# A change to a kernel

A Trainium2 kernel in raw Bass. Each change is traced through the code before it is run; then its result is given, and at the end why.

## The inputs

From the reference program:

~~~python
D_MODEL = 1024
BATCH = 1
SEQ = 1024
DEPTH = 1
DEC_BATCH = 8
DEC_SEQ = 4
PAST_LEN = 256
PAGE_SIZE = 128
SSM_WIDTH = D_MODEL // 2
SSM_GROUP_CH = 16
N_SSM_GROUPS = SSM_WIDTH // SSM_GROUP_CH
SSM_STATE = 64
HEAD_DIM = 64
HEADS_PER_GROUP = D_MODEL // 256
WINDOWS = (128, 512, 2048)
DILATIONS = (1, 4, 16)
N_ATTN_GROUPS = len(WINDOWS)
ATTN_QKV_WIDTH = N_ATTN_GROUPS * HEADS_PER_GROUP * HEAD_DIM
ATTN_OUT_WIDTH = HEADS_PER_GROUP * HEAD_DIM
IN_PROJ_WIDTH = SSM_WIDTH + 3 * ATTN_QKV_WIDTH
N_EXPERT_GROUPS = 4
EXPERTS_PER_GROUP = 8
N_EXPERTS = N_EXPERT_GROUPS * EXPERTS_PER_GROUP
TOP_K_IN_GROUP = 2
EXPERT_FF = D_MODEL // 4
RMS_EPS = 1e-6
NEG_INF = -1e30
kernel_name = "hybrid_s5_dilated_attn_hmoe_step"
~~~

The reference program's inputs, by name, type and shape:

~~~text
x_prompt: float32 [1, 1024, 1024]
x_sample: float32 [8, 4, 1024]
cache_k_w128: float32 [1, 8, 128, 4, 64]
cache_v_w128: float32 [1, 8, 128, 4, 64]
cache_k_w512: float32 [1, 8, 256, 4, 64]
cache_v_w512: float32 [1, 8, 256, 4, 64]
cache_k_w2048: float32 [1, 8, 256, 4, 64]
cache_v_w2048: float32 [1, 8, 256, 4, 64]
state_ssm_re: float32 [1, 8, 32, 64]
state_ssm_im: float32 [1, 8, 32, 64]
c_prompt: float32 [1, 1024]
c_sample: float32 [8, 1024]
w_ada: float32 [1, 1024, 6144]
b_ada: float32 [1, 6144]
g_norm_mix: float32 [1, 1024]
g_norm_ffn: float32 [1, 1024]
g_final: float32 [1024]
w_in: float32 [1, 1024, 2816]
ssm_a_re: float32 [1, 32, 64]
ssm_a_im: float32 [1, 32, 64]
ssm_b_re: float32 [1, 32, 64, 16]
ssm_b_im: float32 [1, 32, 64, 16]
ssm_c_re: float32 [1, 32, 16, 64]
ssm_c_im: float32 [1, 32, 16, 64]
ssm_log_step: float32 [1, 32]
ssm_d: float32 [1, 512]
w_glu: float32 [1, 512, 512]
w_br_ssm: float32 [1, 512, 1024]
w_br_attn: float32 [1, 256, 1024]
w_mgate: float32 [1, 1024, 2048]
b_mgate: float32 [1, 2048]
w_out: float32 [1, 1024, 1024]
w_router_grp: float32 [1, 1024, 4]
b_router_grp: float32 [1, 4]
w_router_exp: float32 [1, 1024, 32]
b_router_exp: float32 [1, 32]
w_exp_gate: float32 [1, 32, 1024, 256]
w_exp_up: float32 [1, 32, 1024, 256]
w_exp_down: float32 [1, 32, 256, 1024]
~~~

## The kernel

This version passes the check below. Parts that the changes do not touch are left out, as marked.

~~~python
import math
from contextlib import ExitStack
import numpy as np
import concourse.bass as bass
from concourse import mybir
ALU = mybir.AluOpType
ACT = mybir.ActivationFunctionType
AX = mybir.AxisListType
F32 = mybir.dt.float32
I32 = mybir.dt.int32
U32 = mybir.dt.uint32
P = 128
D = 1024
KT = D // P
SEQ = 1024
DEC_B, DEC_T = 8, 4
NS = DEC_B * DEC_T
N = SEQ + NS
TT = SEQ // P
NT = TT + 1
CH = 3
CW = N // CH
HEADS, HD = 4, 64
# ... lines 24 to 27 left out
SSM_W, SSM_G, SSM_C, SSM_S = 512, 32, 16, 64
# ... lines 29 to 39 left out
EPS = 1e-6
NEG = -1e30
RING = 4
WB = 256
def rows_of(t):
    return P if t < TT else NS
class Counted:
    def __init__(self, sem):
        self.sem, self.n = sem, 0
    def step(self, eng, ins):
        self.n += 1
        ins.then_inc(self.sem, 1)
        eng.wait_ge(self.sem, self.n)
def build(nc, I, O, scratch):
    ctx = ExitStack()
    with ctx:
        def sb(name, shape, dt=F32, stack=ctx):
            return stack.enter_context(nc.sbuf_tensor(name, shape, dt))
        front_sems = []
        def sem(name):
            if front_sems is not None:
                s = nc.alloc_semaphore(name)
                front_sems.append(s)
                return s
            return ctx.enter_context(nc.semaphore(name))
        ident = sb("ident", [P, P])
# ... lines 66 to 68 left out
        mod_t = sb("mod_t", [P, 6 * KT, 1 + DEC_B])
        prm_t = sb("prm_t", [P, 80])
        gain1 = sb("gain1", [P, KT, 1 + DEC_B])
        q_new = sb("q_new", [P, 6, NS])
        k_new = sb("k_new", [P, 6, NS])
        v_new = sb("v_new", [NS, 3 * WB])
        h_t = sb("h_t", [P, KT * N])
        ring = sb("ring", [P, RING, KT * WB])
# ... lines 77 to 80 left out
        v_rows = big[:, 12672:18816].rearrange("p (g t c) -> p g t c", g=GROUPS, t=TT)
        ht3 = h_t[:, :].rearrange("p (k n) -> p k n", k=KT)
        psum = ctx.enter_context(nc.psum_tensor("psum", [P, 8, 512], F32))
        bank = [psum[:, i, :] for i in range(8)]
        def token_cols(g, t, view):
# ... lines 86 to 90 left out
            return view[:, t:SEQ:8]
        w_in, w_ada = I["w_in"][0], I["w_ada"][0]
        ada_blk = [("ada", b) for b in range(24)]
# ... lines 94 to 96 left out
        for n, b in enumerate(in_blk):
# ... lines 98 to 101 left out
        def block_src(kind, b):
            w, c = (w_ada, b * WB) if kind == "ada" else (w_in, IN_COL[kind] + b * WB)
            return w[:, c:c + WB].rearrange("(k p) c -> p k c", p=P)
        units = [("x", t, hf) for t in range(NT) for hf in range(2)]
        first_unit, last_unit = {}, {}
        for blk in order:
            first_unit[blk] = len(units)
            kind, b = blk
            if kind in "qk":
                units += [(kind, 2 * b + c, n) for c in range(2) for n in range(CH)]
            elif kind in "uv":
# ... lines 113 to 119 stand in the diff
        s_iota = sem("iota_ready")
        s_w = [sem(f"weights{i}_loaded") for i in range(RING)]
        s_unit, s_ev = sem("unit_in_psum"), {"dve": sem("unit_copied_dve"), "act": sem("unit_copied_act")}
        s_ada, s_ac, s_adt, s_modv = (sem("ada_block_in_psum"), sem("ada_block_copied"), sem("ada_rows_turned"),
                                      sem("modulation_ready"))
# ... lines 125 to 130 stand in the diff
        s_ksl = sem("k_rows_stored")
        with ExitStack() as st:
            rows = sb("x_rows", [P, 768], stack=st)
            ada_rows = sb("ada_rows", [P, 4 * D], stack=st)
            c_rows, c_sig = ada_rows[0:1 + DEC_B, 0:D], ada_rows[0:1 + DEC_B, D:2 * D]
            quad = sb("quad", [P, 1 + DEC_B], stack=st)
            c_t = sb("c_t", [P, KT, 32], stack=st)
            p_rows = sb("p_rows", [80, P], stack=st)
            sq = sb("sq", [P, D], stack=st)
            ssq = sb("ssq", [P, NT], stack=st)
            rstd = sb("rstd", [P, NT], stack=st)
# ... lines 142 to 144 left out
            fp = sb("fp", [P, 4], stack=st)
            tmpm = sb("tmpm", [P, 256], stack=st)
            u_s = sb("u_s", [NS, SSM_W], stack=st)
            krow = sb("krow", [P, 2, WB], stack=st)
            xr = big[:, 19584 - NT * D:19584].rearrange("p (t d) -> p t d", t=NT)
            del rows
            k_jobs = [(g, t) for g in range(GROUPS) for t in range(NT)
# ... lines 152 to 158 stand in the diff
                    sp.dma_start(c_rows[0:1, :], I["c_prompt"]).then_inc(s_small, 16)
                    sp.dma_start(c_rows[1:1 + DEC_B, :], I["c_sample"]).then_inc(s_small, 16)
                    sp.dma_start(p_rows[0:48, :], I["b_ada"][0].rearrange("(r c) -> r c", c=P)).then_inc(s_small, 16)
# ... lines 162 to 167 stand in the diff
                            if old[0] == "ada":
                                sp.wait_ge(s_ada, old[1] + 1)
                            else:
# ... lines 171 to 181 stand in the diff
                    sp.dma_start(scratch["u_new"], u_s[:, :]).then_inc(s_us, 16)
                    sp.wait_ge(s_us, 16)
                @block.gpsimd
                def _(pool):
                    c = Counted(s_pool1)
                    c.step(pool, nc.gpsimd.memset(ident[:, :], 0.0))
                    nc.gpsimd.affine_select(out=ident[:, :], in_=ident[:, :], compare_op=ALU.not_equal, fill=1.0,
# ... lines 189 to 192 left out
                    for n, (g, t) in enumerate(k_jobs):
                        pool.wait_ge(s_kt_ev, n + 1)
                        if t < TT:
                            lo = t - (TT - min(WIN[g], SEQ) // P)
                            dst = O["p" + out_k[g]][0, 0].rearrange("s h d -> s (h d)")[lo * P:(lo + 1) * P, :]
                            pool.dma_start(dst, krow[:, n % 2, :]).then_inc(s_ksl, 16)
                        else:
                            dst = O["s" + out_k[g]][0].rearrange("b t h d -> (b t) (h d)")
                            pool.dma_start(dst, krow[0:NS, n % 2, :]).then_inc(s_ksl, 16)
                        pool.wait_ge(s_ksl, 16 * (n + 1))
                @block.tensor
                def _(pe):
                    pe.wait_ge(s_id, 1)
                    pe.wait_ge(s_small, 96)
                    pe.wait_ge(s_silu, 1)
                    for k in range(KT):
                        nc.tensor.transpose(bank[0][:, 16 * k:16 * k + 9], c_rows[:, k * P:(k + 1) * P],
                                            ident[0:9, 0:9])
                    nc.tensor.transpose(bank[0][:, 256:336], p_rows[:, :], ident[0:80, 0:80]).then_inc(s_ct, 1)
                    pe.wait_ge(s_cv, 2)
# ... lines 213 to 251 stand in the diff
                            for e0 in range(last_unit[("k", 2)] - 2, last_unit[("k", 2)]):
                                pe.wait_ge(s_ev[owner[e0]], evac_count(e0))
                        else:
                            pe.wait_ge(s_kt_ev, m0)
                        r = rows_of(t)
                        for c in range(2):
                            m = nc.tensor.transpose(bank[6][0:r, c * P:(c + 1) * P],
                                                    k_t[:, 2 * g + c, t * P:t * P + r], ident[:, :])
                        m.then_inc(s_kt, 1)
                    for n in range(8, len(order)):
                        kind, b = order[n]
                        if kind == "ada":
                            ada(n, b)
                            continue
                        pe.wait_ge(s_w[n % RING], 16 * (n // RING + 1))
                        w = ring[:, n % RING, :].rearrange("p (k c) -> p k c", k=KT)
                        if kind in "qk":
                            for c in range(2):
# ... lines 270 to 275 stand in the diff
                                                             start=(k == 0), stop=(k == KT - 1))
                                        if k == KT - 1:
                                            m.then_inc(s_unit, 1)
                                e += CH
                        else:
                            for t in range(NT):
                                if e in job_at:
                                    turn_k(job_at[e])
                                bank_free(e)
                                for k in range(KT):
                                    if t == TT:
                                        lhs = ht3[:, k, SEQ:N]
                                    elif kind == "u":
                                        lhs = ht3[:, k, t:SEQ:L]
                                    else:
                                        lhs = token_cols(b, t, ht3[:, k, :])
                                    m = nc.tensor.matmul(bank[e % NB][0:rows_of(t), 0:WB], lhs, w[:, k, :],
                                                         start=(k == 0), stop=(k == KT - 1))
# ... lines 294 to 300 stand in the diff
                    s = s_ev[owner[e]]
                    dve = owner[e] == "dve"
                    def copy(dst, view):
                        if dve:
                            return nc.vector.tensor_copy(dst, view)
                        return nc.scalar.activation(dst, view, ACT.Copy)
                    if kind in "qk":
                        dst = q_t if kind == "q" else k_t
                        copy(dst[:, a, b * CW:(b + 1) * CW], src[:, 0:CW]).then_inc(s, 1)
                    elif kind == "u":
                        if b == TT:
                            copy(u_s[:, a * WB:(a + 1) * WB], src[0:NS, 0:WB]).then_inc(s, 1)
                        else:
                            copy(u_rows[:, 16 * a:16 * a + 16, b, :],
                                 src[:, 0:WB].rearrange("p (g c) -> p g c", c=SSM_C)).then_inc(s, 1)
                    elif b == TT:
                        copy(v_new[:, a * WB:(a + 1) * WB], src[0:NS, 0:WB]).then_inc(s, 1)
                    else:
                        copy(v_rows[:, a, b, :], src[:, 0:WB]).then_inc(s, 1)
                @block.scalar
                def _(act):
                    c = Counted(s_act1)
# ... lines 323 to 352 stand in the diff
                def _(dve):
                    c = Counted(s_dve1)
                    V = nc.vector
                    c.step(dve, V.memset(ssq[:, :], 1.0))
                    c.step(dve, V.memset(c_t[:, :, :], 0.0))
                    dve.wait_ge(s_id, 1)
                    c.step(dve, V.tensor_tensor(quad[:, :], ident[:, 0:9], ident[:, 32:41], ALU.add))
                    for i in (64, 96):
                        c.step(dve, V.tensor_tensor(quad[:, :], quad[:, :], ident[:, i:i + 9], ALU.add))
                    dve.wait_ge(s_sig, 1)
                    V.tensor_tensor(c_rows[:, :], c_rows[:, :], c_sig[:, :], ALU.mult).then_inc(s_silu, 1)
                    dve.wait_ge(s_ct, 1)
                    V.tensor_copy(c_t[:, :, 0:9], bank[0][:, 0:P].rearrange("p (k c) -> p k c", c=16)[:, :, 0:9]).then_inc(s_cv, 1)
                    V.tensor_copy(prm_t[:, :], bank[0][:, 256:336]).then_inc(s_cv, 1)
# ... lines 367 to 394 stand in the diff
                        c.step(dve, V.tensor_copy(fp[:, 0:1], ip[:, 0:1]))
                        c.step(dve, V.tensor_scalar(ip[:, 1:2], ip[:, 0:1], 3, None, ALU.bitwise_and))
                        c.step(dve, V.tensor_copy(fp[:, 1:2], ip[:, 1:2]))
                        c.step(dve, V.tensor_scalar(ip[:, 2:3], ip[:, 0:1], 31, 2, ALU.bitwise_and, ALU.logical_shift_right))
                        c.step(dve, V.tensor_copy(fp[:, 2:3], ip[:, 2:3]))
                        c.step(dve, V.tensor_scalar(ip[:, 3:4], ip[:, 0:1], 1, None, ALU.bitwise_and))
                        c.step(dve, V.tensor_copy(fp[:, 3:4], ip[:, 3:4]))
                        for k, (a, b, o0, o1) in enumerate(((3, None, ALU.bitwise_and, None),
# ... lines 403 to 410 left out
                        def additive(dst, w):
                            c.step(dve, V.tensor_scalar(dst, tmpm[:, 0:w], -1.0, -NEG, ALU.add, ALU.mult))
# ... lines 413 to 430 left out
                    def copy_k(n):
# ... lines 432 to 434 left out
                        r = rows_of(k_jobs[n][1])
                        V.tensor_copy(krow[0:r, n % 2, :], bank[6][0:r, 0:WB]).then_inc(s_kt_ev, 1)
                    for e, u in enumerate(units):
                        if u[0] != "x" and units[e - 1][0] == "x":
                            build_masks()
                        for b in range(8, 24):
                            if first_unit[("ada", b)] == e:
# ... lines 442 to 472 stand in the diff
                        dve.wait_ge(s_ev[owner[e0]], evac_count(e0))
                    V.tensor_copy(q_new[:, :, :], q_t[:, :, SEQ:N]).then_inc(s_modv, 1)
                    V.tensor_copy(k_new[:, :, :], k_t[:, :, SEQ:N]).then_inc(s_modv, 1)
        att = [(g, t) for g in range(GROUPS) for t in range(TT)]
        has_prev = [(g == 0 and t >= 1) or (g == 1 and t >= 4) for g, t in att]
        nkb = [2 if h else 1 for h in has_prev]
        kb_before = [sum(nkb[:u]) for u in range(len(att) + 1)]
        NU = len(att)
        def place(rows, g, t):
# ... lines 482 to 485 left out
            return rows[t:SEQ:8]
        OB = 4
# ... lines 488 to 494 left out
        with ExitStack() as st:
# ... lines 496 to 499 left out
            with nc.Block() as block:
                @block.gpsimd
                def _(pool):
                    zeros = ring[:, 3, 0:D]
                    nc.gpsimd.memset(zeros, 0.0).then_inc(s_zr, 1)
                    pool.wait_ge(s_zr, 1)
                    for b in range(ROUNDS + 1, NBLK, 2):
                        pool.wait_ge(s_pv, (b - ROUNDS + 1) * NU // NBLK)
                        pool.dma_start(scratch["expert_rows"][b * P:(b + 2) * P, :].rearrange("(b p) d -> p b d", p=P),
                                       zeros.unsqueeze(1).to_broadcast([P, 2, D])).then_inc(s_zst, 16)
                    total = 0
                    for g in range(GROUPS):
                        for t in range(TT):
                            dst = O[f"pv{g}"][0, 0].rearrange("s h d -> s (h d)")
                            if g == 0:
                                if t != TT - 1:
                                    continue
                            elif g == 1:
                                if t < 4:
                                    continue
                                dst = dst.rearrange("(i r) c -> r i c", r=4)[t % 4]
                            else:
                                dst = dst.rearrange("(i r) c -> r i c", r=8)[t]
                            pool.dma_start(dst, v_rows[:, g, t, :]).then_inc(s_vst, 16)
                            total += 1
                        dst = O[f"sv{g}"][0].rearrange("b t h d -> (b t) (h d)")
                        pool.dma_start(dst, v_new[:, g * WB:(g + 1) * WB]).then_inc(s_vst, 16)
# ... lines 527 to 530 left out
                def _(pe):
                    def scores(u):
# ... lines 533 to 535 left out
                        for h in range(HEADS):
# ... lines 537 to 539 left out
                            kk = k_t[lo:lo + HD, 2 * g + k2, :]
                            if not has_prev[u]:
                                keys, w = token_cols(g, t, kk), P
                            elif g == 0:
                                keys, w = kk[:, (t - 1) * P:(t + 1) * P], 2 * P
# ... lines 545 to 610 left out
                def _(act):
                    A = nc.scalar
                    for i in range(NU + 2):
                        if i < NU:
# ... lines 615 to 618 left out
                            for s in range(HEADS):
                                h = 2 * (s % 2) + s // 2
                                m = A.activation(p_sb[:, i % 2, s, 0:w], s_sb[:, i % 2, s, 0:w], ACT.Exp,
                                                 bias=o_sb[:, i % OB, h, HD:HD + 1], scale=1.0,
                                                 accum_out=o_sb[:, i % OB, h, HD + 1:HD + 2])
                            m.then_inc(s_p, 1)
                        if 1 <= i <= NU:
                            for x in range(kb_before[i - 1], kb_before[i]):
                                if x % 2 == 0:
# ... lines 628 to 630 left out
                                    A.activation(pt_sb[:, (i - 1) % 2, x - kb_before[i - 1], :, :],
                                                 bank[4].rearrange("p (s c) -> p s c", s=HEADS), ACT.Copy).then_inc(s_pta, 1)
                        if i >= 2:
                            u = i - 2
                            act.wait_ge(s_pv, u + 1)
                            A.activation(o_sb[:, u % OB, :, 0:HD], bank[6 + u % 2][:, 0:WB].rearrange("p (h d) -> p h d", h=HEADS),
                                         ACT.Copy).then_inc(s_o, 1)
                @block.sync
                def _(sp):
                    for b in range(2):
                        sp.dma_start(ring[:, b, :].rearrange("p (k c) -> p k c", k=KT),
                                     I["w_mgate"][0][:, b * WB:(b + 1) * WB].rearrange("(k p) c -> p k c", p=P)).then_inc(s_gw[b], 16)
                    for u, (g, t) in enumerate(att):
                        sp.wait_ge(s_o, u + 1)
                        sp.wait_ge(s_p, u + 1)
                        dst = place(scratch["att_rows"].rearrange("n g h d -> n g (h d)")[:, g, :], g, t)
                        sp.dma_start(dst, o_sb[:, u % OB, :, :].rearrange("p h d -> p (h d)")).then_inc(s_st[u % OB], 16)
# ... lines 648 to 708 left out
        with ExitStack() as st:
# ... lines 710 to 735 left out
            with nc.Block() as block:
                @block.sync
                def _(sp):
                    def load_cache(src, dst, s, g):
                        rows = src[0].rearrange("n s h d -> n s (h d)")
                        if g < 2:
                            for b in range(KB[g]):
                                sp.dma_start(dst[:, :, b, :], rows[:, b * P:(b + 1) * P, :].rearrange("n s c -> s n c")).then_inc(s, 16)
# ... lines 744 to 747 left out
                    sp.dma_start(par_rows[0:16, :], I["ssm_a_re"][0].rearrange("(n r) s -> n (r s)", r=2)).then_inc(s_pl, 16)
                    sp.dma_start(par_rows[16:32, :], I["ssm_a_im"][0].rearrange("(n r) s -> n (r s)", r=2)).then_inc(s_pl, 16)
                    sp.dma_start(ls[32:48, :], I["ssm_log_step"][0].rearrange("(n r) -> n r", r=2)).then_inc(s_pl, 16)
                    for i, nm_ in enumerate(("ssm_b_re", "ssm_b_im")):
                        for r in range(2):
                            sp.dma_start(b_raw[64 * r:64 * r + 64, i, :, :],
                                         I[nm_][0].rearrange("(n r) s c -> r s n c", r=2)[r]).then_inc(s_bl, 16)
                    for i, nm_ in enumerate(("ssm_c_re", "ssm_c_im")):
                        for n in range(SP2):
                            sp.dma_start(c_rows4[16 * (n % 8):16 * (n % 8) + 16, 2 * i + n // 8, :].rearrange("c (r s) -> c r s", r=2),
                                         I[nm_][0, 2 * n:2 * n + 2].rearrange("r c s -> c r s")).then_inc(s_cl, 16)
                    for i, nm_ in enumerate(("state_ssm_re", "state_ssm_im")):
                        sp.dma_start(h_rows4[:, i, :], I[nm_][0].rearrange("b (n r) s -> (b n) (r s)", r=2)).then_inc(s_hl, 16)
                    for g in range(GROUPS):
# ... lines 762 to 767 left out
                        if g:
                            sp.wait_ge(s_or, g)
                            for h in range(HEADS):
                                sp.dma_start(scratch["att_rows"][SEQ:N, g - 1, h, :], d_sb[h * NS:(h + 1) * NS, :]).then_inc(s_ost, 16)
                    sp.wait_ge(s_or, GROUPS)
                    for h in range(HEADS):
                        sp.dma_start(scratch["att_rows"][SEQ:N, GROUPS - 1, h, :], d_sb[h * NS:(h + 1) * NS, :]).then_inc(s_ost, 16)
# ... lines 775 to 780 left out
                    sp.dma_start(merge[1][0:NS, TT - 5].rearrange("p g h d -> p (g h d)"),
                                 scratch["att_rows"][SEQ:N].rearrange("n g h d -> n (g h d)")).then_inc(s_all, 16)
# ... lines 783 to 802 left out
                def _(pe):
# ... lines 804 to 819 left out
                    T_.transpose(bank[3][:, 0:48], par_rows[:, :], ident[0:48, 0:48]).then_inc(s_pt4, 1)
# ... lines 821 to 831 left out
                    for g in range(GROUPS):
# ... lines 833 to 863 left out
                        nc.tensor.transpose(bank[0][:, DK[g]:DK[g] + NS], st_sb[0:NS, 2, :], ident[0:NS, 0:NS]).then_inc(s_sp, 1)
# ... lines 865 to 868 left out
                        nc.tensor.transpose(bank[1][0:NS, 256:256 + P], p2[:, DK[g]:DK[g] + NS], ident[:, :]).then_inc(s_ptp, 1)
# ... lines 870 to 883 left out
                        nc.tensor.transpose(bank[3][:, 256:256 + HD], o2[:, :], ident[0:HD, 0:HD]).then_inc(s_orp, 1)
# ... lines 885 to 897 left out
                def _(dve):
# ... lines 899 to 910 left out
                    V.tensor_copy(par_rows[32:48, :].rearrange("p (r s) -> p r s", r=2),
                                  ls[32:48, :].unsqueeze(2).to_broadcast([16, 2, SSM_S])).then_inc(s_dtr, 1)
# ... lines 913 to 919 left out
                    dve.sem_inc(s_a3, 1)
# ... lines 921 to 929 left out
                    dve.sem_inc(s_a3, 1)
# ... lines 931 to 935 left out
                    dve.sem_inc(s_cah, 1)
# ... lines 937 to 951 left out
                    dve.sem_inc(s_pw, 1)
# ... lines 953 to 1009 left out
                    V.memset(merge[1][:, TT - 5].rearrange("p g h d -> p (g h d)"), 1.0).then_inc(s_clr, 1)
                    k = 0
                    src = (co, si)
                    for _ in range(3):
                        dst = (sm[:, k, :], sm[:, 14 + k, :])
# ... lines 1015 to 1018 left out
                        src, k = dst, 1 - k
# ... lines 1020 to 1023 left out
                    while w < NCH:
# ... lines 1025 to 1028 left out
                        if w < NCH:
                            dst = (sm[:, k, :], sm[:, 14 + k, :])
# ... lines 1031 to 1034 left out
                            src, k = dst, 1 - k
# ... lines 1036 to 1042 left out
                    dve.sem_inc(s_dif, 1)
# ... lines 1044 to 1057 left out
                    dve.sem_inc(s_mrg, 1)
# ... lines 1059 to 1063 left out
                def _(act):
                    A = nc.scalar
                    done = [0]
                    def finish(step):
                        for u in range(done[0], done[0] + FILL[step]):
# ... lines 1069 to 1071 left out
                            A.activation(g_sb[:, u % GB, :], bank[4 + u % 4][:, 0:CW], ACT.Sigmoid,
                                         bias=prm_t[:, 64 + u // 3:65 + u // 3]).then_inc(s_gc, 1)
# ... lines 1074 to 1076 left out
                            if u % 6 == 5 and b < 8:
                                act.dma_start(ring[:, b % 2, :].rearrange("p (k c) -> p k c", k=KT),
                                              I["w_mgate"][0][:, b * WB:(b + 1) * WB].rearrange("(k p) c -> p k c", p=P)).then_inc(s_gw[b % 2], 16)
# ... lines 1080 to 1086 left out
                    A.activation(sm[:, 6, :], sm[:, 3, :], ACT.Exp, scale=float(L)).then_inc(s_a4, 1)
# ... lines 1088 to 1091 left out
                    for g in range(GROUPS):
# ... lines 1093 to 1096 left out
                        A.activation(p2[:, 0:wd], s2[:, 0:wd], ACT.Exp, bias=d_sb[:, HD:HD + 1], scale=1.0,
                                     accum_out=d_sb[:, HD + 1:HD + 2]).then_inc(s_pe, 1)
# ... lines 1099 to 1101 left out
                        A.activation(o2[:, :], bank[2][0:HD, 0:P], ACT.Copy).then_inc(s_oa, 1)
# ... lines 1103 to 1106 left out
                    A.activation(small[1][:, :, :, :], small[0][:, :, :, :], ACT.Exp, scale=-1.0).then_inc(s_ex, 1)
# ... lines 1108 to 1120 left out
        with ExitStack() as st:
# ... lines 1122 to 1129 left out
            with nc.Block() as block:
                @block.sync
                def _(sp):
                    sp.dma_start(d_row, I["ssm_d"].to_broadcast([SSM_C, SSM_W])).then_inc(s_dl, 16)
                    sp.wait_ge(s_usz, 1)
                    for t in range(DEC_T):
                        src = scratch["u_new"].rearrange("(b t) (g c) -> t b g c", t=DEC_T, c=SSM_C)[t]
                        sp.dma_start(us[0:8, :, DEC_T + t, :], src).then_inc(s_usl, 16)
                        sp.dma_start(us[8:16, :, t, :], src).then_inc(s_usl, 16)
# ... lines 1139 to 1143 left out
                    sp.dma_start(ring[:, 3, :].rearrange("p (k c) -> p k c", k=4),
                                 I["w_glu"][0].rearrange("(k p) c -> p k c", p=P)).then_inc(s_wg, 16)
# ... lines 1146 to 1157 left out
                def _(act):
                    A = nc.scalar
                    for i in range(8):
                        act.wait_ge(s_ut, i + 1)
                        A.activation(u_t[:, 4 * i:4 * i + 4, 0:NCH], bank[i % 2].rearrange("p (g c) -> p g c", g=4), ACT.Copy).then_inc(s_ue, 1)
                    act.wait_ge(s_ust, 1)
                    A.activation(u_t[:, :, NCH:NCH + 16], bank[2].rearrange("p (g c) -> p g c", c=16), ACT.Copy).then_inc(s_ue, 1)
                    for i in range(8):
                        act.wait_ge(s_g, i + 1)
                        A.activation(g_all.rearrange("p (n r) c -> p r n c", r=2)[:, i % 2, 4 * (i // 2):4 * (i // 2) + 4, :],
                                     bank[4 + i % 4][0:SSM_C].rearrange("p (n c) -> p n c", n=4), ACT.Copy).then_inc(s_ge, 1)
                    act.wait_ge(s_deye, 1)
                    def copy_w(n):
# ... lines 1171 to 1173 left out
                        A.activation(w_sb[:, n % 2, :, :], bank[4 + n % 2][:, 0:2 * P].rearrange("p (i c) -> p i c", i=2), ACT.Copy).then_inc(s_we, 1)
                    copy_w(0)
                    for n in range(SP2):
# ... lines 1177 to 1179 left out
                        src = bank[6 + n % 2]
                        src = src[:, 0:272].rearrange("p (i c) -> p i c", i=2)
                        A.activation(v_both[:, :, n, 1:1 + NCH], src[:, :, 0:NCH], ACT.Copy)
                        A.activation(vs[:, :, n, :], src[:, :, NCH:136], ACT.Copy).then_inc(s_ve, 1)
# ... lines 1184 to 1201 left out
                def _(pe):
# ... lines 1203 to 1210 left out
                    pe.wait_ge(s_usl, 16 * 2 * DEC_T)
# ... lines 1212 to 1303 left out
                def _(dve):
# ... lines 1305 to 1321 left out
                    V.tensor_tensor(d_eye, d_row.rearrange("p (g c) -> p g c", g=SSM_G),
                                    ident[0:SSM_C, 0:SSM_C].unsqueeze(1).to_broadcast([SSM_C, SSM_G, SSM_C]), ALU.mult).then_inc(s_deye, 1)
# ... lines 1324 to 1328 left out
                    for q in range(4):
# ... lines 1330 to 1350 left out
                        dve.sem_inc(s_x, 1)
# ... lines 1352 to 1358 left out
                    dve.sem_inc(s_fin, 1)
# ... lines 1360 to 1405 left out
        with ExitStack() as st:
# ... lines 1407 to 1414 left out
            with nc.Block() as block:
                @block.sync
                def _(sp):
                    sp.dma_start(w_bs[:, :, :], I["w_br_ssm"][0].rearrange("(k p) c -> p k c", p=P)).then_inc(s_br, 16)
                    sp.dma_start(w_ba[:, :, :], I["w_br_attn"][0].rearrange("(k p) c -> p k c", p=P)).then_inc(s_br, 16)
                    for u in range(8 * CH):
# ... lines 1421 to 1424 left out
                        if 3 <= u < 7:
                            sp.dma_start(ring[:, u - 3, :].rearrange("p (k c) -> p k c", k=KT),
                                         w_o[:, (u - 3) * WB:(u - 2) * WB].rearrange("(k p) c -> p k c", p=P)).then_inc(s_w5[u - 3], 16)
                        if 7 <= u < 7 + TT:
                            sp.dma_start(x2[:, u - 7, :], I["x_prompt"][0, (u - 7) * P:(u - 6) * P, :]).then_inc(s_xr5, 16)
                    sp.wait_ge(s_md, 8 * CH)
                    sp.dma_start(x2_s, I["x_sample"].rearrange("b t d -> (b t) d")).then_inc(s_xr5, 16)
                    sp.dma_start(w_r[:, :, 0:NG], I["w_router_grp"][0].rearrange("(k p) e -> p k e", p=P)).then_inc(s_rt, 16)
# ... lines 1433 to 1805 left out
        with ExitStack() as st:
# ... lines 1807 to 1815 left out
            with nc.Block() as block:
# ... lines 1817 to 1859 left out
                def _(pe):
                    T_ = nc.tensor
                    def turn_x(b):
                        i = b % 2
                        pe.wait_ge(s_xg[i], 16 * (b // 2 + 1))
                        if b >= 1:
                            pe.wait_ge(s_txc, b)
                        for k in range(KT):
                            m = T_.transpose(bank[2 + k // 4][:, (k % 4) * P:(k % 4 + 1) * P], xg[i][:, k * P:(k + 1) * P], ident[:, :])
                        m.then_inc(s_tx, 1)
# ... lines 1870 to 2035 left out
            with nc.Block() as block:
# ... lines 2037 to 2051 left out
                def _(sp):
                    sp.dma_start(g_row, I["g_final"].rearrange("(o d) -> o d", o=1).to_broadcast([P, D])).then_inc(s_gf, 16)
                    for t in range(NT):
                        sp.wait_ge(s_y8, t + 1)
                        dst = O["y_p"][0, t * P:(t + 1) * P, :] if t < TT else O["y_s"].rearrange("b t d -> (b t) d")
# ... lines 2057 to 2104 left out
def kernel(**inputs):
# ... lines 2106 to 2116 left out
    for name, shape in _SCRATCH:
        scratch[name] = nc.dram_tensor("tmp_" + name, shape, F32).ap()
# ... lines 2119 to 2121 left out
~~~

## The check

Each version is built for the chip and then run in the instruction-level simulator with its race detector on. The run must end, and the outputs must be finite and agree with the reference within bounds. A version can fail by a data race, a semaphore race, a deadlock, NaN or inf, wrong values, a read of memory that it has not written, or a refusal by the build. The simulator fills memory that was never written with NaN and refuses most reads of bytes that still belong to an earlier tile.

## Change 1, to the kernel above

~~~diff
--- before.py
+++ after.py
@@ -113,7 +113,7 @@
                 units += [(kind, b, t) for t in range(NT)]
             last_unit[blk] = len(units)
         NB = 6
-        owner = ["dve" if (e % 2 == 0 or u == ("x", TT, 1)) else "act" for e, u in enumerate(units)]
+        owner = ["dve" if (e % 2 == 0 or e < 8) else "act" for e in range(len(units))]
         def evac_count(e):
             return sum(1 for i in range(e + 1) if owner[i] == owner[e])
         s_id, s_small, s_xrow = sem("identity_ready"), sem("small_loaded"), [sem(f"x_rows_loaded{i}") for i in range(2)]
@@ -125,6 +125,7 @@
         s_ct, s_cv = sem("cond_transposed"), sem("cond_copied")
         s_sig, s_silu, s_ssq, s_ms, s_sqrt, s_xn = (sem("cond_sigmoid"), sem("cond_silu"), sem("square_sums"),
                                                      sem("mean_square"), sem("root_ready"), sem("x_normed"))
+        s_hmd, s_hma = sem("channels_modulated_dve"), sem("channels_modulated_act")
         s_dve1, s_act1, s_pool1 = sem("dve_chain1"), sem("act_chain1"), sem("pool_chain1")
         s_kt, s_kt_ev = sem("k_rows_in_psum"), sem("k_rows_copied")
         s_us = sem("u_sample_stored")
@@ -152,7 +153,7 @@
                       if t == TT or t >= TT - min(WIN[g], SEQ) // P]
             job_at = {last_unit[("k", 2)] + 3 + 2 * n: n for n in range(len(k_jobs))}
             def ada_bank(b):
-                return bank[5 if b < 8 and b % 2 else 7][:, 0:WB]
+                return bank[7][:, 0:WB]
             with nc.Block() as block:
                 @block.sync
                 def _(sp):
@@ -162,6 +163,10 @@
                     sp.dma_start(p_rows[48:56, :], I["g_norm_mix"][0].rearrange("(r c) -> r c", c=P)).then_inc(s_small, 16)
                     sp.dma_start(p_rows[56:64, :], I["g_norm_ffn"][0].rearrange("(r c) -> r c", c=P)).then_inc(s_small, 16)
                     sp.dma_start(p_rows[64:80, :], I["b_mgate"][0].rearrange("(r c) -> r c", c=P)).then_inc(s_small, 16)
+                    for i in range(2):
+                        sp.dma_start(xr[:, 4 * i:4 * i + 4, :],
+                                     I["x_prompt"][0, 4 * i * P:4 * (i + 1) * P].rearrange("(t p) d -> p t d", p=P)).then_inc(s_xrow[i], 16)
+                    sp.dma_start(xr[0:NS, TT, :], I["x_sample"].rearrange("b t d -> (b t) d")).then_inc(s_xrow[1], 16)
                     for n, blk in enumerate(order):
                         if n >= RING:
                             old = order[n - RING]
@@ -171,11 +176,6 @@
                                 sp.wait_ge(s_unit, last_unit[old])
                         sp.dma_start(ring[:, n % RING, :].rearrange("p (k c) -> p k c", k=KT),
                                      block_src(*blk)).then_inc(s_w[n % RING], 16)
-                        if n in (0, 1):
-                            sp.dma_start(xr[:, 4 * n:4 * n + 4, :],
-                                         I["x_prompt"][0, 4 * n * P:4 * (n + 1) * P].rearrange("(t p) d -> p t d", p=P)).then_inc(s_xrow[n], 16)
-                        if n == 1:
-                            sp.dma_start(xr[0:NS, TT, :], I["x_sample"].rearrange("b t d -> (b t) d")).then_inc(s_xrow[n], 16)
                     for w in range(2):
                         e = units.index(("u", w, TT))
                         sp.wait_ge(s_ev[owner[e]], evac_count(e))
@@ -213,39 +213,51 @@
                     def ada(n, b):
                         pe.wait_ge(s_w[n % RING], 16 * (n // RING + 1))
                         w = ring[:, n % RING, :].rearrange("p (k c) -> p k c", k=KT)
-                        if b >= 2:
-                            pe.wait_ge(s_ac, b - 1 if b < 8 else b)
+                        if b >= 1:
+                            pe.wait_ge(s_ac, b)
                         for k in range(KT):
                             m = nc.tensor.matmul(ada_bank(b)[32 * (k % 4):32 * (k % 4) + 32, :], c_t[:, k, :], w[:, k, :],
                                                  start=(k < 4), stop=(k >= 4))
                         m.then_inc(s_ada, 1)
                     def turn_ada(tiles, copied):
                         pe.wait_ge(s_ac, copied)
-                        for i in range(tiles):
+                        for i in tiles:
                             m = nc.tensor.matmul(bank[6][:, 9 * i:9 * i + 9], ada_rows[:, i * P:(i + 1) * P], quad[:, :], start=True, stop=True)
                         m.then_inc(s_adt, 1)
                     def bank_free(e):
                         if e >= NB:
                             pe.wait_ge(s_ev[owner[e - NB]], evac_count(e - NB))
-                    for n in range(8):
+                    def turn_x(tiles):
+                        for t in tiles:
+                            pe.wait_ge(s_xn, t + 1)
+                            for hf in range(2):
+                                e = 2 * t + hf
+                                bank_free(e)
+                                r = rows_of(t)
+                                for k in range(4):
+                                    m = nc.tensor.transpose(bank[e % NB][:, k * P:k * P + r],
+                                                            xr[0:r, t, (4 * hf + k) * P:(4 * hf + k + 1) * P],
+                                                            ident[0:r, 0:r])
+                                m.then_inc(s_unit, 1)
+                    turn_x(range(4))
+                    ada(0, 0)
+                    ada(1, 1)
+                    turn_x(range(4, NT))
+                    ada(2, 2)
+                    ada(3, 3)
+                    turn_ada(range(8), 4)
+                    ada(4, 4)
+                    pe.wait_ge(s_modv, 1)
+                    for n in range(5, 8):
                         ada(n, n)
-                    turn_ada(16, 8)
-                    e = 0
-                    for t in range(NT):
-                        pe.wait_ge(s_xn, t + 1)
-                        for hf in range(2):
-                            bank_free(e)
-                            r = rows_of(t)
-                            for k in range(4):
-                                m = nc.tensor.transpose(bank[e % NB][:, k * P:k * P + r],
-                                                        xr[0:r, t, (4 * hf + k) * P:(4 * hf + k + 1) * P],
-                                                        ident[0:r, 0:r])
-                            m.then_inc(s_unit, 1)
-                            e += 1
-                    for e0 in range(2 * NT - 2, 2 * NT):
-                        pe.wait_ge(s_ev[owner[e0]], evac_count(e0))
-                    for e0 in range(2 * NT - 4, 2 * NT - 2):
-                        pe.wait_ge(s_ev[owner[e0]], evac_count(e0))
+                        turn_ada(range(2 * n - 2, 2 * n), n)
+                    turn_ada(range(14, 16), 8)
+                    e = 2 * NT
+                    def channel_ready(k):
+                        if k % 2 == 0:
+                            pe.wait_ge(s_hmd, 2 + k // 2)
+                        else:
+                            pe.wait_ge(s_hma, 1 + k // 2)
                     def turn_k(m0):
                         g, t = k_jobs[m0]
                         if m0 == 0:
@@ -270,6 +282,8 @@
                                 for j in range(CH):
                                     bank_free(e + j)
                                 for k in range(KT):
+                                    if e == 2 * NT:
+                                        channel_ready(k)
                                     for j in range(CH):
                                         m = nc.tensor.matmul(bank[(e + j) % NB][:, 0:CW], w[:, k, c * P:(c + 1) * P],
                                                              ht3[:, k, j * CW:(j + 1) * CW],
@@ -294,7 +308,7 @@
                                 m.then_inc(s_unit, 1)
                                 e += 1
                     pe.wait_ge(s_kt_ev, len(k_jobs))
-                    turn_ada(32, 24)
+                    turn_ada(range(32), 24)
                 def copy_unit(e, u, eng, nceng):
                     kind, a, b = u
                     src = bank[e % NB]
@@ -323,30 +337,32 @@
                     act.wait_ge(s_small, 96)
                     nc.scalar.activation(c_sig[:, :], c_rows[:, :], ACT.Sigmoid).then_inc(s_sig, 1)
                     act.wait_ge(s_dve1, 1)
-                    for t in range(NT):
-                        r = rows_of(t)
-                        if t == 0:
-                            act.wait_ge(s_xrow[0], 16)
-                        if t == 4:
-                            act.wait_ge(s_xrow[1], 32)
-                        c.step(act, nc.scalar.activation(sq[0:r, :], xr[0:r, t, :], ACT.Square,
-                                                         accum_out=ssq[0:r, t:t + 1]))
-                    act.sem_inc(s_ssq, 1)
-                    act.wait_ge(s_ms, 1)
-                    nc.scalar.activation(rstd[:, :], ssq[:, :], ACT.Sqrt).then_inc(s_sqrt, 1)
-                    act.wait_ge(s_modv, 1)
+                    for part, tiles in enumerate((range(4), range(4, NT))):
+                        act.wait_ge(s_xrow[part], 16 * (part + 1))
+                        for t in tiles:
+                            r = rows_of(t)
+                            c.step(act, nc.scalar.activation(sq[0:r, :], xr[0:r, t, :], ACT.Square,
+                                                             accum_out=ssq[0:r, t:t + 1]))
+                        act.sem_inc(s_ssq, 1)
+                        act.wait_ge(s_ms, part + 1)
+                        cols = slice(tiles[0], tiles[-1] + 1)
+                        nc.scalar.activation(rstd[:, cols], ssq[:, cols], ACT.Sqrt).then_inc(s_sqrt, 1)
                     for e, u in enumerate(units):
+                        if u[0] != "x" and units[e - 1][0] == "x":
+                            act.wait_ge(s_modv, 2)
+                            act.wait_ge(s_ev["dve"], evac_count(2 * NT - 2))
+                            act.wait_ge(s_ev["act"], evac_count(2 * NT - 1))
+                            for k in range(1, KT, 2):
+                                nc.scalar.activation(ht3[:, k, 0:SEQ], ht3[:, k, 0:SEQ], ACT.Identity,
+                                                     bias=mod_t[:, k, 0:1], scale=gain1[:, k, 0:1]).then_inc(s_hma, 1)
                         if owner[e] != "act":
                             continue
                         act.wait_ge(s_unit, e + 1)
                         if u[0] == "x":
                             _, t, hf = u
-                            for k in range(4):
-                                kk = 4 * hf + k
-                                m = nc.scalar.activation(ht3[:, kk, t * P:(t + 1) * P],
-                                                         bank[e % NB][:, k * P:(k + 1) * P], ACT.Identity,
-                                                         bias=mod_t[:, kk, 0:1], scale=gain1[:, kk, 0:1])
-                            m.then_inc(s_ev["act"], 1)
+                            r = rows_of(t)
+                            nc.scalar.activation(ht3[:, 4 * hf:4 * hf + 4, t * P:t * P + r],
+                                                 bank[e % NB].rearrange("p (k n) -> p k n", k=4)[:, :, 0:r], ACT.Copy).then_inc(s_ev["act"], 1)
                         else:
                             copy_unit(e, u, act, nc.scalar)
                 @block.vector
@@ -367,28 +383,57 @@
                     def copy_ada(b):
                         dve.wait_ge(s_ada, b + 1)
                         if b == 8:
-                            dve.wait_ge(s_adt, 1)
+                            dve.wait_ge(s_adt, 5)
                         V.tensor_copy(ada_rows[:, (b if b < 8 else b - 8) * WB:(b + 1 if b < 8 else b - 7) * WB],
                                       ada_bank(b)).then_inc(s_ac, 1)
-                    for b in range(5):
+                    def normalise(part, tiles):
+                        dve.wait_ge(s_ssq, part + 1)
+                        cols = slice(tiles[0], tiles[-1] + 1)
+                        V.tensor_scalar(ssq[:, cols], ssq[:, cols], 1.0 / D, EPS, ALU.mult, ALU.add).then_inc(s_ms, 1)
+                        dve.wait_ge(s_sqrt, part + 1)
+                        c.step(dve, V.reciprocal(rstd[:, cols], rstd[:, cols]))
+                        for t in tiles:
+                            r = rows_of(t)
+                            V.tensor_scalar(xr[0:r, t, :], xr[0:r, t, :], rstd[0:r, t:t + 1], None, ALU.mult).then_inc(s_xn, 1)
+                    def copy_turned(units_):
+                        for e in units_:
+                            if owner[e] != "dve":
+                                continue
+                            _, t, hf = units[e]
+                            r = rows_of(t)
+                            dve.wait_ge(s_unit, e + 1)
+                            V.tensor_copy(ht3[:, 4 * hf:4 * hf + 4, t * P:t * P + r],
+                                          bank[e % NB].rearrange("p (k n) -> p k n", k=4)[:, :, 0:r]).then_inc(s_ev["dve"], 1)
+                    normalise(0, range(4))
+                    copy_turned(range(8))
+                    copy_ada(0)
+                    normalise(1, range(4, NT))
+                    copy_ada(1)
+                    copy_turned(range(8, 2 * NT))
+                    copy_ada(2)
+                    copy_ada(3)
+                    dve.wait_ge(s_cv, 2)
+                    dve.wait_ge(s_adt, 1)
+                    V.tensor_tensor(mod_t[:, 0:8, :], bank[6][:, 0:72].rearrange("p (k c) -> p k c", c=9),
+                                    prm_t[:, 0:8].unsqueeze(2).to_broadcast([P, 8, 9]), ALU.add).then_inc(s_modv, 1)
+                    for b in range(4, 8):
                         copy_ada(b)
-                    dve.wait_ge(s_ssq, 1)
-                    V.tensor_scalar(ssq[:, :], ssq[:, :], 1.0 / D, EPS, ALU.mult, ALU.add).then_inc(s_ms, 1)
-                    dve.wait_ge(s_sqrt, 1)
-                    c.step(dve, V.reciprocal(rstd[:, :], rstd[:, :]))
-                    for t in range(NT):
-                        r = rows_of(t)
-                        V.tensor_scalar(xr[0:r, t, :], xr[0:r, t, :], rstd[0:r, t:t + 1], None, ALU.mult).then_inc(s_xn, 1)
-                    for b in range(5, 8):
-                        copy_ada(b)
-                    dve.wait_ge(s_adt, 1)
-                    dve.wait_ge(s_cv, 2)
-                    c.step(dve, V.tensor_tensor(mod_t[:, 0:16, :], bank[6][:, 0:144].rearrange("p (k c) -> p k c", c=9),
-                                                prm_t[:, 0:16].unsqueeze(2).to_broadcast([P, 16, 9]), ALU.add))
+                    dve.wait_ge(s_adt, 5)
+                    c.step(dve, V.tensor_tensor(mod_t[:, 8:16, :], bank[6][:, 72:144].rearrange("p (k c) -> p k c", c=9),
+                                                prm_t[:, 8:16].unsqueeze(2).to_broadcast([P, 8, 9]), ALU.add))
                     c.step(dve, V.tensor_scalar(gain1[:, :, :], mod_t[:, 8:16, :], 1.0, None, ALU.add))
                     c.step(dve, V.tensor_tensor(gain1[:, :, :], gain1[:, :, :],
                                                 prm_t[:, 48:56].unsqueeze(2).to_broadcast([P, KT, 9]), ALU.mult))
                     dve.sem_inc(s_modv, 1)
+                    dve.wait_ge(s_ev["act"], evac_count(2 * NT - 1))
+                    dve.wait_ge(s_ev["dve"], evac_count(2 * NT - 2))
+                    h_s = ht3[:, :, SEQ:N].rearrange("p k (b t) -> p k b t", t=DEC_T)
+                    per_seq = [P, KT, DEC_B, DEC_T]
+                    c.step(dve, V.tensor_tensor(h_s, h_s, gain1[:, :, 1:9].unsqueeze(3).to_broadcast(per_seq), ALU.mult))
+                    V.tensor_tensor(h_s, h_s, mod_t[:, 0:8, 1:9].unsqueeze(3).to_broadcast(per_seq), ALU.add).then_inc(s_hmd, 1)
+                    for k in range(0, KT, 2):
+                        V.tensor_scalar(ht3[:, k, 0:SEQ], ht3[:, k, 0:SEQ], gain1[:, k, 0:1], mod_t[:, k, 0:1],
+                                        ALU.mult, ALU.add).then_inc(s_hmd, 1)
                     def build_masks():
                         dve.wait_ge(s_iota, 2)
                         c.step(dve, V.tensor_copy(fq[:, 0, :], iq[:, :]))
@@ -442,31 +487,14 @@
                                 copy_ada(b)
                         if e in job_at:
                             copy_k(job_at[e])
-                        if owner[e] != "dve":
+                        if u[0] == "x" or owner[e] != "dve":
                             continue
                         dve.wait_ge(s_unit, e + 1)
-                        if u[0] == "x":
-                            _, t, hf = u
-                            if t < TT:
-                                for k in range(4):
-                                    kk = 4 * hf + k
-                                    m = V.tensor_scalar(ht3[:, kk, t * P:(t + 1) * P], bank[e % NB][:, k * P:(k + 1) * P],
-                                                        gain1[:, kk, 0:1], mod_t[:, kk, 0:1], ALU.mult, ALU.add)
-                                m.then_inc(s_ev["dve"], 1)
-                            else:
-                                for k in range(4):
-                                    kk = 4 * hf + k
-                                    dst = ht3[:, kk, SEQ:N].rearrange("p (b t) -> p b t", t=DEC_T)
-                                    src = bank[e % NB][:, k * P:k * P + NS].rearrange("p (b t) -> p b t", t=DEC_T)
-                                    c.step(dve, V.tensor_tensor(dst, src, gain1[:, kk, 1:9].unsqueeze(2).to_broadcast([P, DEC_B, DEC_T]), ALU.mult))
-                                    m = V.tensor_tensor(dst, dst, mod_t[:, kk, 1:9].unsqueeze(2).to_broadcast([P, DEC_B, DEC_T]), ALU.add)
-                                m.then_inc(s_ev["dve"], 1)
-                        else:
-                            copy_unit(e, u, dve, V)
+                        copy_unit(e, u, dve, V)
                     for b in range(8, 24):
                         if first_unit[("ada", b)] == len(units):
                             copy_ada(b)
-                    dve.wait_ge(s_adt, 2)
+                    dve.wait_ge(s_adt, 6)
                     V.tensor_tensor(mod_t[:, 16:48, :], bank[6][:, 0:288].rearrange("p (k c) -> p k c", c=9),
                                     prm_t[:, 16:48].unsqueeze(2).to_broadcast([P, 32, 9]), ALU.add).then_inc(s_modv, 1)
                     for e0 in (len(units) - 1, len(units) - 2):
~~~

### Trace

1. Hunks in order.
- `owner`: units 0..7 all go to dve, and unit 17 moves to act.
- New semaphores `s_hmd`, `s_hma`.
- `ada_bank` is always bank 7.
- SP: the x loads are issued before the weight loads.
- PE: `turn_x` is split into tiles 0..3 and 4..8 between ada blocks. `turn_ada` takes tile ranges on bank 6. `channel_ready` waits are added.
- The `channel_ready` call sits in the q/k branch at `e == 2 * NT`.
- The final `turn_ada(range(32), 24)`.
- ACT: square sums in two parts, plain copies of x units, then in-place modulation of odd k.
- DVE: `normalise`, `copy_turned`, `mod_t` in two halves, the sample modulation and even k. `s_adt` waits become 5 and 6.

2. Counts. There are 18 x units, e = 2t+hf. Units owned by dve: 0..7, 8, 10, 12, 14, 16, so `evac_count(16)` = 13. Units owned by act: 9, 11, 13, 15, 17, so `evac_count(17)` = 5. `copy_turned(range(8))` gives 8 increments and `copy_turned(range(8, 18))` gives 5, total 13. The ACT loop gives 5. From e=18 the alternation is unchanged.

3. Loads. `s_xrow[0]` gets 16 and `s_xrow[1]` gets 16+16. ACT waits `16 * (part + 1)`, so 16 then 32. Both are full totals, so no partial DMA completion can satisfy them.

4. Statistics. ACT part 0: four squares, each waited through `c.step`, then `sem_inc(s_ssq)`. DVE waits 1, scales `ssq[:, 0:4]`, `s_ms`=1. ACT takes the root of columns 0:4, `s_sqrt`=1. DVE inverts with `c.step` and scales xr tiles 0..3, `s_xn` 1..4. Could ACT's part 1 touch what DVE still uses? It writes `ssq[:, 4:9]` and `rstd[:, 4:9]` and reads xr tiles 4..8, all disjoint from part 0. Part 1 repeats with count 2. Tile 8 fills only rows 0:32, and the other rows hold 1.0 from the memset that `act.wait_ge(s_dve1, 1)` covers.

5. PE start. Bank 0 holds the conditioning transposes, and `pe.wait_ge(s_cv, 2)` comes before `turn_x`, so unit 0 may overwrite it. Unit 6 waits for dve count 1 and unit 7 for 2. DVE is then in `copy_turned(range(8))`, which follows `normalise(0, ...)`, so both proceed.

6. Does the interleaving cycle?
- PE after unit 7: ada(0) to bank 7, `s_ada`=1. DVE `copy_ada(0)`, `s_ac`=1.
- PE ada(1) waits `s_ac` 1. DVE meanwhile does `normalise(1)`, which needs `s_ssq` 2. ACT reaches that without any x unit, and its `s_ms` 2 comes from this same normalise.
- PE `turn_x(range(4, NT))`: unit 8 waits dve 3 (held). Unit 14 waits `evac_count(8)` = 9, which DVE gives after `copy_ada(1)`, whose matmul was already issued. Unit 15 waits act 1: ACT copies unit 9 on `s_unit` 10. Unit 16 waits dve 10, and unit 17 waits act 2.
- PE ada(2) waits `s_ac` 2, ada(3) waits `s_ac` 3. DVE copies 2 and 3 after unit 16. SP loads block 4 on `s_ada` 1, and so on. No cycle.

7. Aliases. `c_rows` and `c_sig` lie in `ada_rows`. `copy_ada(0)` overwrites the first block of `c_rows` rows. The PE transposes that read them end before `s_ct`, on which DVE has waited, and the product that read `c_sig` ended before `s_silu`, which PE waited on before those transposes. Closed.

8. Turned ada rows. `turn_ada(range(8), 4)`: tiles 0..7 are columns 0:1024, blocks 0..3, and the wait is 4. It writes bank 6 columns 0:72, `s_adt`=1. DVE reads them into `mod_t[:, 0:8]`, `s_modv`=1. Can PE write bank 6 while DVE reads it? ada(4) goes to bank 7, then `pe.wait_ge(s_modv, 1)` precedes the next bank 6 write. n=5: tiles 8,9 are block 4, wait 5. n=6: tiles 10,11, wait 6. n=7: tiles 12,13, wait 7. Then tiles 14,15, wait 8. `s_adt` ends at 1+3+1 = 5, which DVE waits for. Each tile is a complete start/stop matmul, so a cleared bit loses no sum; as the Trainium skill's PSUM page states, `first_mm` clears bits, not data.

9. Bank 7 reuse. ada(b) waits `s_ac` b, which means blocks 0..b-1 are copied. So a single bank is enough for every b. `copy_ada(8)` overwrites `ada_rows` columns 0:256 and waits `s_adt` 5, after every front turn. The last turn makes 6, matching the final wait.

10. `mod_t[:, 0:8]` is read later by DVE itself. Is that write waited on? PE waits `s_modv` 1 before ada(5), and DVE's `copy_ada(5)` waits `s_ada` 6, so the write is ordered before the modulation. ACT waits `s_modv` 2, issued after the `c.step` on `gain1`.

11. Modulation inputs. ACT waits dve 13 and act 5, and DVE waits act 5 and dve 13. All plain copies are complete for both. The copied slices match: `4 * hf:4 * hf + 4` with columns t*128 to t*128+r, the last one 1024:1056. The bank view of 4x128 cut to r reads only transposed columns.

12. Concurrent writers. DVE writes `ht3[:, :, 1024:1056]` and even k columns 0:1024; ACT writes odd k columns 0:1024. No shared byte. `u_rows` in the passing code is likewise written in interleaved strides by both engines, so stride hulls are not what is compared. The mult on `h_s` is stepped before the add.

13. Legality. The `h_s` ops have three free dimensions (8, 8, 4), with `gain1` strides 9, 1, 0. The Trainium skill's page on DVE scalar operands gives `tensor_tensor` three 3-D patterns, and its SBUF page keeps the partition count separate from the step pairs, so three free dimensions fit. The in-place `tensor_scalar` has exact overlap and two fp32 pointer scalars.

14. PE consumption. `s_hmd`: 1 for sample columns, then 2,3,4,5 for k=0,2,4,6. `channel_ready` waits 2,3,4,5. `s_hma` 1..4 for k=1,3,5,7 against 1+k//2 = 1..4. The k=0 wait of 2 covers the sample columns of every k. Only the first group, e=18, waits; later matmuls follow all eight waits on the same queue. This sits in the q/k branch, so it relies on the first input block being q or k. The `order` lines are left out. `turn_k` runs only in the u/v branch: 16 jobs reach 33 units past the last k, so q cannot follow k 2 until the jobs end. That does not settle whether a u block could come first, though v alone (27 units) is too short.

15. Removed waits on x evacuations. Units 18..23 use banks 0..5 and `bank_free` waits for units 12..17. `turn_k` on bank 6 follows `s_hmd` ≥ 2, which DVE gives after reading `mod_t[:, 8:16]`. k_t and v_rows overlap xr, but they are written only after units ≥ 18, when PE has finished the transposes. `build_masks` also follows the act 5 wait.

16. Forecast. No cycle, count error or unordered pair appears in the printed lines. The riskiest access is PE reading `ht3` at e=18 while two engines rewrite it, closed by `channel_ready(k)` provided a q or k block is first. The residual risk is that unseen order. A pass is expected.

Verdict before the run: it passes the check (chance of passing: 87 in 100).

### Result

The version passed the check. It also gave the right result on a Trainium2 chip.

## Why change 1 passed

A near version failed with a data race:

~~~text
RaceCondition: Single-core race (core 0)
READ(h_t) without proper synchronization with prior op WRITE(h_t) which is Activation instruction #15, but this READ is only synchronized with Activation instructions through #14.
Prior Instruction I-1424 : ACT Activation wait:S[unit_in_psum]>=14 out=[dt.float32@h_t_set+4992:[[8448, 128], [1056, 4], [1, 128]]] in=[dt.float32@psum_set+512:[[4096, 128], [1, 512]], 0, 1, 0] func=ActivationFunctionType.Copy  update:S[unit_copied_act]++1
[cut]
~~~

From that version to this one:

~~~diff
--- before.py
+++ after.py
@@ -352,4 +352,5 @@
                             act.wait_ge(s_modv, 2)
                             act.wait_ge(s_ev["dve"], evac_count(2 * NT - 2))
+                            act.wait_ge(s_ev["act"], evac_count(2 * NT - 1))
                             for k in range(1, KT, 2):
                                 nc.scalar.activation(ht3[:, k, 0:SEQ], ht3[:, k, 0:SEQ], ACT.Identity,
@@ -426,4 +427,5 @@
                     dve.sem_inc(s_modv, 1)
                     dve.wait_ge(s_ev["act"], evac_count(2 * NT - 1))
+                    dve.wait_ge(s_ev["dve"], evac_count(2 * NT - 2))
                     h_s = ht3[:, :, SEQ:N].rearrange("p k (b t) -> p k b t", t=DEC_T)
                     per_seq = [P, KT, DEC_B, DEC_T]
~~~

The easiest place to break is ACT's new in-place modulation. ACT copies units 9, 11, 13, 15 and 17 into `ht3` channels 4..7, then reads channels 5 and 7 back. Queue order does not order that read after the copies complete; this rule comes from the near version's message. For VectorE, the Trainium skill likewise denies that its drain makes a same-engine read-after-write safe.

The line that holds is `act.wait_ge(s_ev["act"], evac_count(2 * NT - 1))`, count 5.

The message fits its absence. ACT's instructions are one sigmoid, nine squares, two roots, then the copies of units 9, 11 and 13. Thus #15 is the unit 13 copy, which `unit_in_psum]>=14` and offset 4992 (4·1056 + 6·128) confirm. ACT knew only #14, the unit 11 copy: before transposing unit 17, PE ran `bank_free(17)` and waited for that copy. The message does not name the reader; it is likely the k = 5 modulation, since k = 1 and 3 are filled by DVE and DVE's own modulation already waited for act 5.

The added `dve.wait_ge(s_ev["dve"], evac_count(2 * NT - 2))`, count 13, waits for DVE's own copies. Whether its absence alone would fail was not run.

The trace in hindsight. The forecast was right. Step 11 decided it: both engines wait for act 5 and dve 13, and step 2's counts recount correctly. It does not say why an engine must wait for its own copies, and step 16 ranks `channel_ready(k)` as the riskiest access instead, so the real danger was closed without being singled out. Step 14 rested on the omitted `order` lines; step 15's k_t overlap with xr rested on an omitted layout. Step 12's remark on stride hulls was a guess about the checker from `u_rows`. The result settles, for this kernel, the doubts about the first input block, the three-free-dimension operands and the interleaved writers.

To carry over. When a PSUM evacuation becomes a plain copy followed by an in-place pass over the same SBUF tensor, check that each engine's pass is ordered after its own last copy, by a wait or an explicit drain, as well as after the other engine's.
